# A change to a kernel

A Trainium2 kernel in Tile for eight cores. Each change is traced through the code before it is run; then its result is given, and at the end why.

## The inputs

From the reference program:

~~~python
D_MODEL = 2048
BATCH = 1
SEQ = 256
DEPTH = 1
MEM_LEN = 256
D_MIX = D_MODEL
POOL_WIDTH = D_MIX // 4
POOL_WINDOWS = (2, 4, 8, 16)
POOL_GROUPS = len(POOL_WINDOWS)
POOL_GROUP_DIM = POOL_WIDTH // POOL_GROUPS
MLA_V_DIM = 128
MLA_HEADS = (D_MIX // 2) // MLA_V_DIM
MLA_NOPE_DIM = 128
MLA_ROPE_DIM = 64
MLA_QK_DIM = MLA_NOPE_DIM + MLA_ROPE_DIM
Q_LORA_RANK = 512
KV_LORA_RANK = 256
X_HEADS = 4
X_WIDTH = D_MIX // 4
X_HEAD_DIM = X_WIDTH // X_HEADS
D_FF = 5632
CONV_WIDTH = 3
ROPE_THETA = 10000.0
NORM_EPS = 1e-6
Q_BLOCK = 128
IN_COLS = POOL_WIDTH + Q_LORA_RANK + KV_LORA_RANK + MLA_ROPE_DIM + X_WIDTH
IN_SPLITS = (
    POOL_WIDTH,
    POOL_WIDTH + Q_LORA_RANK,
    POOL_WIDTH + Q_LORA_RANK + KV_LORA_RANK,
    POOL_WIDTH + Q_LORA_RANK + KV_LORA_RANK + MLA_ROPE_DIM,
)
kernel_name = "hybrid_pool_mla_memxattn_convglu"
_drawn_inputs = setup_float32
def setup_float32(seed: int = 0) -> dict:
    key = jax.random.key(0)
    ks = jax.random.split(key, 24)
    f32 = jnp.float32
    L = DEPTH
    def nrm(k, shape, scale):
        return jax.random.normal(k, shape, f32) * scale
    def gain(k, n):
        return 1.0 + 0.02 * jax.random.normal(k, (L, n), f32)
    return {
        "x": nrm(ks[0], (BATCH, SEQ, D_MODEL), 1.0),
        "mem": nrm(ks[1], (BATCH, MEM_LEN, D_MODEL), 1.0),
        "g_mix": gain(ks[2], D_MODEL),
        "w_in": nrm(ks[3], (L, D_MODEL, IN_COLS), D_MODEL ** -0.5),
        "g_q_lat": gain(ks[4], Q_LORA_RANK),
        "w_q_up": nrm(ks[5], (L, Q_LORA_RANK, MLA_HEADS * MLA_QK_DIM), Q_LORA_RANK ** -0.5),
        "g_kv_lat": gain(ks[6], KV_LORA_RANK),
        "w_kv_up": nrm(ks[7], (L, KV_LORA_RANK, MLA_HEADS * (MLA_NOPE_DIM + MLA_V_DIM)), KV_LORA_RANK ** -0.5),
        "g_q_mla": gain(ks[8], MLA_QK_DIM),
        "g_k_mla": gain(ks[9], MLA_QK_DIM),
        "w_pool": nrm(ks[10], (L, POOL_GROUPS, POOL_GROUP_DIM, POOL_GROUP_DIM), POOL_GROUP_DIM ** -0.5),
        "pool_scale": 1.0 + 0.1 * jax.random.normal(ks[11], (L, POOL_WIDTH), f32),
        "g_mem": gain(ks[12], D_MODEL),
        "w_mem_kv": nrm(ks[13], (L, D_MODEL, 2 * X_WIDTH), D_MODEL ** -0.5),
        "g_q_x": gain(ks[14], X_HEAD_DIM),
        "g_k_x": gain(ks[15], X_HEAD_DIM),
        "w_o": nrm(ks[16], (L, D_MIX, D_MODEL), D_MIX ** -0.5),
        "g_ffn": gain(ks[17], D_MODEL),
        "w_gate": nrm(ks[18], (L, D_MODEL, D_FF), D_MODEL ** -0.5),
        "w_up": nrm(ks[19], (L, D_MODEL, D_FF), D_MODEL ** -0.5),
        "conv_w": nrm(ks[20], (L, CONV_WIDTH, D_FF), CONV_WIDTH ** -0.5),
        "conv_b": nrm(ks[21], (L, D_FF), 0.01),
        "w_down": nrm(ks[22], (L, D_FF, D_MODEL), D_FF ** -0.5),
    }
def setup_float32(seed=0):
    import zlib
    import numpy as np
    out = dict(_drawn_inputs(seed))
    spreads = {}
    factors = {'g_mix': 5.477,
     'g_q_lat': 8.0,
     'g_kv_lat': 8.0,
     'g_q_mla': 8.0,
     'g_k_mla': 8.0,
     'g_mem': 8.0,
     'g_q_x': 8.0,
     'g_k_x': 8.0,
     'g_ffn': 4.067,
     'conv_b': 26.708}
    for name, (base, spread) in spreads.items():
        noise = np.random.default_rng([zlib.crc32(name.encode()), seed]).standard_normal(out[name].shape)
        drawn = base * np.exp(spread * noise) if base else spread * noise
        out[name] = __import__('jax').numpy.asarray(drawn.astype(out[name].dtype))
    for name, factor in factors.items():
        out[name] = (out[name] * factor).astype(out[name].dtype)
    return out
def setup_inputs():
    return {k: jnp.asarray(v).astype(jnp.bfloat16) for k, v in setup_float32(0).items()}
~~~

## The kernel

This version passes the check below.

~~~python
import contextlib
import math
import numpy as np
import ml_dtypes
import concourse.bass as bass
from concourse import mybir
ACT = mybir.ActivationFunctionType
ALU = mybir.AluOpType
AX = mybir.AxisListType
BF = mybir.dt.bfloat16
F32 = mybir.dt.float32
F16 = mybir.dt.float16
EPS = 1e-6
ET = mybir.EngineType
GROUPS = [list(range(8))]
def input_shard_spec():
    a = ("core_a", "core_b", "hbm")
    return {
        "w_in": (None, None, a),
        "w_q_up": (None, None, a),
        "w_kv_up": (None, None, a),
        "w_pool": (None, ("core_a", "core_b"), None, "hbm"),
        "pool_scale": (None, a),
        "w_mem_kv": (None, None, a),
        "w_o": (None, None, a),
        "g_ffn": (None, a),
        "w_gate": (None, None, a),
        "w_up": (None, None, a),
        "conv_w": (None, None, a),
        "conv_b": (None, a),
        "w_down": (None, None, a),
    }
def _constants():
    bf = ml_dtypes.bfloat16
    tok = np.arange(256)
    band = np.zeros((4, 256, 256), np.float64)
    for g, w in enumerate((2, 4, 8, 16)):
        for t in range(256):
            lo = max(0, t - w + 1)
            band[g, lo : t + 1, t] += 1.0 / min(t + 1, w)
            band[g, t, t] -= 1.0
    band = band.reshape(4, 2, 128, 256).transpose(0, 2, 1, 3)
    inv = 1.0 / (10000.0 ** (np.arange(32, dtype=np.float32) / 32))
    ang = tok[:, None].astype(np.float32) * inv[None, :].astype(np.float32)
    cos, sin = np.cos(ang), np.sin(ang)
    c64 = np.concatenate([cos, cos], 1)
    s64 = np.concatenate([sin, sin], 1)
    cst = np.concatenate([c64.T, s64.T], 0)
    nat = 16.0 * np.stack([c64, s64], 1).reshape(2, 128, 2, 64).transpose(1, 0, 2, 3)
    ident = np.eye(128)
    q = np.arange(128)
    mask = np.where(q[None, :] <= q[:, None], 0.0, -1e30)
    cb = np.concatenate([ident, mask], 1)
    iskey = np.array([1.0, 1.0, 0.0, 0.0]).reshape(4, 1, 1) * np.ones((4, 128, 1))
    flag = np.concatenate([iskey, 1.0 - iskey], 2).astype(np.float32)
    band = band.reshape(4, 128, 512)
    return (
        np.ascontiguousarray(band).astype(np.float16),
        np.ascontiguousarray(cst).astype(np.float16),
        np.ascontiguousarray(nat).astype(np.float16),
        np.ascontiguousarray(cb).astype(bf),
        flag,
    )
def kernel(tc, ins, outs):
    nc = tc.nc
    band_np, cst_np, nat_np, cb_np, flag_np = _constants()
    flag_d = nc.inline_tensor(flag_np, "flag_const")
    band_d = nc.inline_tensor(band_np, "band_const")
    cst_d = nc.inline_tensor(cst_np, "cst_const")
    nat_d = nc.inline_tensor(nat_np, "nat_const")
    cb_d = nc.inline_tensor(cb_np, "cb_const")
    I = {k: (v[0] if k not in ("w_pool",) else v[0, 0]) for k, v in ins.items()}
    out = outs[0][0]
    with tc.sbuf_pool(name="w", bufs=1) as W, tc.psum_pool(name="ps", bufs=1) as PS:
        nsm = [0]
        early = contextlib.ExitStack()
        EP = early.enter_context(tc.sbuf_pool(name="early", bufs=1))
        def T(shape, dt, name):
            return W.tile(shape, dt, name=name)
        def col(name=None):
            nsm[0] += 1
            return W.tile([128, 1], F32, name=name or f"col{nsm[0]}")
        nc.scalar.preload_act_table_set("natural_log_exp_and_others")
        nhalf = W.tile([128, 4], F32, name="nhalf")
        nc.gpsimd.memset(nhalf[:], -0.5)
        consts = {}
        def const(v):
            if v not in consts:
                consts[v] = W.tile([128, 1], F32, name=f"const{len(consts)}")
                nc.gpsimd.memset(consts[v][:], v)
            return consts[v][:]
        for v in (256.0 * EPS, EPS / 256.0, 0.5 * EPS):
            const(v)
        def rsqrt(dst, src, scale, bias):
            nsm[0] += 1
            ln = W.tile([128, src.shape[-1]], F32, name=f"ln{nsm[0]}")
            nc.scalar.activation(
                ln[:], src, ACT.Ln, scale=scale, bias=const(bias) if isinstance(bias, float) else bias
            )
            nc.scalar.activation(dst, ln[:], ACT.Exp, scale=-0.5)
            return ln
        def pst(name, dt=F32):
            return PS.tile([128, 512 if dt == F32 else 1024], dt, tag="t", bufs=3, name=name)
        def psb(name):
            return PS.tile([128, 512], F32, tag="b", bufs=4, name=name)[:, 0:256]
        x_n = EP.tile([128, 2, 2048], BF, name="x_n")
        m_n = EP.tile([128, 2, 2048], BF, name="m_n")
        w_in = EP.tile([128, 16, 232], BF, name="w_in_s")
        cb = T([128, 256], BF, "cb")
        ident = cb[:, 0:128]
        maskb = cb[:, 128:256]
        idh = T([128, 128], F16, "idh")
        gm2 = T([128, 2, 16], BF, "gm2")
        z = T([128, 2, 8, 232], F16, "z")
        z_mine = T([128, 2, 232], F16, "z_mine")
        mkv = T([128, 8, 256], F16, "mkv")
        mkv_mine = T([128, 2, 128], F16, "mkv_mine")
        yA = T([128, 8, 256], BF, "yA")
        yA_mine = T([128, 256], BF, "yA_mine")
        yB = T([128, 8, 256], BF, "yB")
        yB_mine = T([128, 256], BF, "yB_mine")
        hT = [T([128, 8, 256], BF, f"hT{j}") for j in range(2)]
        h_mine = [T([128, 256], BF, f"h_mine{j}") for j in range(2)]
        st = T([128, 8, 2], F32, "st")
        st_mine = T([128, 2], F32, "st_mine")
        aT = [T([128, 8, 256], BF, f"aT{i}") for i in range(5)]
        a_mine = [T([128, 256], BF, f"a_mine{i}") for i in range(6)]
        aT5 = T([128, 4, 256], BF, "aT5")
        oT = hT
        o_mine = [T([128, 256], BF, f"o_mine{t}") for t in range(2)]
        shared = [z, mkv, yA, yB, *hT, st, *aT, aT5]
        with tc.collective(
            replica_groups=GROUPS, shared_outs=[s[:] for s in shared], sems=16
        ) as cc, tc.manual_schedule(
            engines={ET.PE, ET.Activation, ET.DVE, ET.Pool, ET.SP}
        ):
            sem_it = iter(cc.sems)
            def send(dst, src, acquire, repeat="R p f -> S p R f", sizes=None):
                s = next(sem_it)
                inc = cc.remote_dma_broadcast_einops(dst, src, remote_sem=s, repeat=repeat, sizes=sizes)
                cc.wait_inc(s, inc, acquire=[acquire])
            def gate(dma, after):
                tc.add_manual_dep(
                    dma.ins, after.ins.name,
                    mybir.DependencyInfo(mybir.DependencyClass.Sync, mybir.DependencyReason.DATA),
                    reason="keep the DMA queues free for the exchange",
                )
            ld = nc.sync.dma_start
            stg = T([64, 128], BF, "stg")
            nc.gpsimd.memset(stg[:], 0.0)
            stg2 = T([32, 128], BF, "stg2")
            nc.gpsimd.memset(stg2[:], 0.0)
            ld(out=x_n[:, 0, :], in_=I["x"][0:128, :])
            ld(out=cb[:], in_=cb_d[:, :])
            ld(out=gm2[:, 0, :], in_=I["g_mix"].rearrange("(p k) -> p k", k=16))
            ld(out=x_n[:, 1, :], in_=I["x"][128:256, :])
            w_inv = I["w_in"].rearrange("(p k) c -> p k c", k=16)
            ld(out=w_in[:, 0:8, :], in_=w_inv[:, 0:8, :])
            ld(out=w_in[:, 8:16, :], in_=w_inv[:, 8:16, :])
            ld(out=gm2[:, 1, :], in_=I["g_mem"].rearrange("(p k) -> p k", k=16))
            w_mem = EP.tile([128, 16, 128], BF, name="w_mem")
            ld(out=w_mem[:], in_=I["w_mem_kv"].rearrange("(p k) c -> p k c", k=16))
            ld(out=m_n[:, 0, :], in_=I["mem"][0:128, :])
            gkl = T([128, 2], BF, "gkl")
            ld(out=gkl[:], in_=I["g_kv_lat"].rearrange("(p k) -> p k", k=2))
            wkv = T([128, 2, 256], BF, "wkv")
            ld(out=wkv[:], in_=I["w_kv_up"].rearrange("(p k) c -> p k c", k=2))
            pid_sp = nc.sync.partition_id()
            h_sp = pid_sp // 2
            flag = T([128, 2], F32, "flag")
            ld(out=flag[:], in_=flag_d[bass.ds(h_sp, 1), :, :].rearrange("o p c -> (o p) c"))
            ld(out=stg2[0:1, :], in_=ins["g_q_mla"][:, 0:128])
            ld(out=stg2[1:2, :], in_=ins["g_k_mla"][:, 0:128])
            ld(out=stg2[5:6, 0:64], in_=ins["g_q_mla"][:, 128:192])
            ld(out=stg2[5:6, 64:96], in_=ins["g_q_mla"][:, 160:192])
            ld(out=stg2[5:6, 96:128], in_=ins["g_q_mla"][:, 128:160])
            ld(out=stg2[4:5, 0:64], in_=ins["pool_scale"][:, :])
            ld(out=stg2[2:3, :], in_=ins["g_q_x"][:, :])
            ld(out=stg2[3:4, :], in_=ins["g_k_x"][:, :])
            pid_pe = nc.tensor.partition_id()
            h_pe = pid_pe // 2
            v_pe = h_pe * 256 + 1024 + (pid_pe % 2) * 64
            onesb = T([128, 1], BF, "onesb")
            nc.gpsimd.memset(onesb[:], 1.0)
            onesf = T([128, 128], F32, "onesf")
            nc.gpsimd.memset(onesf[:], 1.0)
            warm = T([128, 128], BF, "warm")
            nc.vector.memset(warm[:], 0.0)
            pw = PS.tile([128, 512], F32, name="pw")
            def fill(n):
                for _ in range(n):
                    nc.tensor.matmul(pw[:, 0:128], warm[:], warm[:], start=True, stop=True)
            fill(28)
            def transposed(xn, t, nm, gain=None):
                xT = EP.tile([128, 16, 128], BF if gain is None else F16, tag="xT", bufs=2, name=f"{nm}T{t}")
                for half in range(2):
                    ps = pst(f"{nm}tp{t}{half}", BF)
                    for k in range(8):
                        nc.tensor.transpose(ps[:, k * 128 : k * 128 + 128], xn[:, t, half * 8 + k :: 16], ident)
                    hk = slice(half * 8, half * 8 + 8)
                    src = ps.rearrange("p (k t) -> p k t", k=8)
                    if gain is not None:
                        nc.vector.tensor_tensor(
                            xT[:, hk, :], src, gain[:, hk].unsqueeze(2).broadcast_to([128, 8, 128]), ALU.mult
                        )
                    elif half == 0 or t == 0:
                        nc.vector.tensor_copy(xT[:, hk, :], src)
                    else:
                        nc.scalar.activation(xT[:, hk, :], src, ACT.Copy)
                return xT
            nc.vector.tensor_copy(idh[:], ident)
            idf = T([128, 128], F32, "idf")
            nc.vector.tensor_copy(idf[:], ident)
            xTs, rss = [], []
            for t in range(2):
                scr = EP.tile([128, 2048], BF, tag="scr", bufs=1, name=f"xscr{t}")
                ms = col()
                nc.scalar.activation(scr[:], x_n[:, t, :], ACT.Square, scale=16.0 / math.sqrt(2048.0), accum_out=ms[:])
                rs = col()
                rsqrt(rs[:], ms[:], 1.0, 256.0 * EPS)
                rss.append(rs)
                xTs.append(transposed(x_n, t, "x", gm2[:, 0, :]))
            evz = []
            for t in range(2):
                ps = psb(f"zps{t}")
                for k in range(16):
                    nc.tensor.matmul(ps[:, 0:232], xTs[t][:, k, :], w_in[:, k, :], start=(k == 0), stop=(k == 15))
                evz.append(nc.scalar.activation(z_mine[:, t, :], ps[:, 0:232], ACT.Copy, scale=rss[t][:]))
                send(z[:, t], z_mine[:, t, :], z[:, t])
            def ldz(out, in_):
                gate(ld(out=out, in_=in_), evz[1])
            wq = T([128, 4, 192], BF, "wq")
            nat = T([128, 2, 2, 64], F16, "nat")
            ldz(nat[:], nat_d[:, :, :, :])
            gkr = T([128, 64], BF, "gkr")
            ldz(gkr[:], ins["g_k_mla"][:, 128:192].broadcast_to([128, 64]))
            ldz(wq[:], I["w_q_up"].rearrange("(p k) c -> p k c", k=4))
            gql = T([128, 4], BF, "gql")
            ldz(gql[:], I["g_q_lat"].rearrange("(p k) -> p k", k=4))
            cst = T([128, 256], F16, "cst")
            ldz(cst[:], cst_d[:, :])
            ldz(m_n[:, 1, :], I["mem"][128:256, :])
            band = T([128, 512], F16, "band")
            ldz(band[:], band_d[bass.ds(h_sp, 1), :, :].rearrange("o p c -> (o p) c"))
            wpool = T([128, 64], BF, "wpool")
            ldz(wpool[:], I["w_pool"])
            ldz(stg[48:50, :], I["g_ffn"].rearrange("(j p) -> j p", p=128))
            cw = I["conv_w"].rearrange("j c -> (j c)")
            ldz(stg[0:33, 0:64], cw.rearrange("(r c) -> r c", c=64))
            ldz(stg[0:32, 64:128], cw[64:2112].rearrange("(r c) -> r c", c=64))
            ldz(stg[33:44, 0:64], I["conv_b"].rearrange("(r c) -> r c", c=64))
            ldz(stg[33:43, 64:128], I["conv_b"][64:704].rearrange("(r c) -> r c", c=64))
            xr = T([128, 2, 256], BF, "xr")
            ldz(xr[:], I["x"][:, bass.ds(pid_sp * 256, 256)].rearrange("(t p) c -> p t c", p=128))
            wgu = T([128, 16, 2, 704], BF, "wgu")
            guc = []
            for c0, c1, kk in ((0, 256, 8), (256, 704, 4)):
                for s, nm in ((0, "w_gate"), (1, "w_up")):
                    src = I[nm].rearrange("(k p) c -> p k c", p=128)
                    for k in range(0, 16, kk):
                        guc.append((wgu[:, k : k + kk, s, c0:c1], src[:, k : k + kk, c0:c1]))
            ldz(*guc[0])
            w_memg = EP.tile([128, 16, 128], F16, name="w_memg")
            for k in range(0, 16, 4):
                nc.vector.tensor_tensor(
                    w_memg[:, k : k + 4, :], w_mem[:, k : k + 4, :],
                    gm2[:, 1, k : k + 4].unsqueeze(2).broadcast_to([128, 4, 128]), ALU.mult,
                )
            mTs, mrs = [], []
            mps2 = PS.tile([128, 512], F32, tag="b", bufs=4, name="mps")
            mps = [mps2[:, 0:256], mps2[:, 256:512]]
            msm = T([128, 2], F32, "msm")
            rsm = T([128, 2], F32, "rsm")
            ms2 = col()
            def mem_sq(t):
                scr = EP.tile([128, 2048], BF, tag="scr", bufs=1, name=f"mscr{t}")
                a = 16.0 / math.sqrt(2048.0)
                ms = msm[:, t : t + 1]
                if t == 0:
                    nc.scalar.activation(scr[:], m_n[:, t, :], ACT.Square, scale=a, accum_out=ms)
                else:
                    nc.scalar.activation(scr[:, 0:1024], m_n[:, t, 0:1024], ACT.Square, scale=a, accum_out=ms)
                    nc.vector.scalar_tensor_tensor(
                        scr[:, 1024:2048], m_n[:, t, 1024:2048], a * a, m_n[:, t, 1024:2048], ALU.mult, ALU.mult, accum_out=ms2[:]
                    )
                    nc.vector.tensor_tensor(ms, ms, ms2[:], ALU.add)
            def mem_up(t):
                for k in range(16):
                    nc.tensor.matmul(mps[t][:, 0:128], mTs[t][:, k, :], w_memg[:, k, :], start=(k == 0), stop=(k == 15))
            def mem_norm():
                sk, rk, fk = (T([128, 2], F32, n) for n in ("sk", "rk", "fk"))
                for t in range(2):
                    kscr = W.tile([128, 128], BF, name=f"kscr{t}")
                    nc.scalar.activation(
                        kscr[:], mps[t][:, 0:128], ACT.Square, scale=rsm[:, t : t + 1], accum_out=sk[:, t : t + 1]
                    )
                rsqrt(rk[:], sk[:], 1.0 / 128.0, EPS / 256.0)
                nc.vector.tensor_scalar(fk[:], rk[:], flag[:, 0:1], flag[:, 1:2], ALU.mult, ALU.add)
                for t in range(2):
                    ev = nc.vector.tensor_scalar(
                        mkv_mine[:, t, :], mps[t][:, 0:128], rsm[:, t : t + 1], fk[:, t : t + 1], ALU.mult, ALU.mult
                    )
                return ev
            fill(10)
            mem_sq(0)
            mTs.append(transposed(m_n, 0, "m"))
            wkvs = T([128, 2, 256], F16, "wkvs")
            for k in range(2):
                nc.vector.tensor_scalar(wkvs[:, k, :], wkv[:, k, :], gkl[:, k : k + 1], None, ALU.mult)
            cg = T([128, 2, 2, 64], F32, "cg")
            nc.gpsimd.tensor_tensor(cg[:], nat[:], gkr[:].unsqueeze(1).unsqueeze(1).broadcast_to([128, 2, 2, 64]), ALU.mult)
            wqs = T([128, 4, 256], F16, "wqs")
            def q_weights():
                for k in range(4):
                    nc.vector.tensor_scalar(wqs[:, k, 0:192], wq[:, k, :], gql[:, k : k + 1], None, ALU.mult)
                nc.vector.tensor_scalar(wqs[:, :, 192:224], wqs[:, :, 160:192], -1.0, None, ALU.mult)
                nc.vector.tensor_copy(wqs[:, :, 224:256], wqs[:, :, 128:160])
            stT = T([128, 52], F32, "stT")
            gqk = col("gqk")
            ggx = col("ggx")
            csg = T([128, 256], F32, "csg")
            st2 = T([128, 8], F32, "st2")
            def vectors():
                pstg = pst("pstg2", BF)
                nc.tensor.transpose(pstg[:, 0:8], stg2[0:8, :], cb[0:8, 0:8])
                nc.vector.tensor_copy(st2[:], pstg[:, 0:8])
                nc.vector.tensor_scalar(gqk[:], st2[:, 0:1], st2[:, 1:2], 0.0625, ALU.mult, ALU.mult)
                nc.vector.tensor_tensor(ggx[:], st2[:, 2:3], st2[:, 3:4], ALU.mult)
            def rope_table():
                nc.vector.tensor_scalar(csg[:], cst[:], st2[:, 5:6], 0.0625, ALU.mult, ALU.mult)
            def vectors2():
                pstg = pst("pstg", BF)
                nc.tensor.transpose(pstg[:, 0:52], stg[0:52, :], cb[0:52, 0:52])
                nc.vector.tensor_copy(stT[:], pstg[:, 0:52])
            zf = z.rearrange("p t r c -> p t (r c)")
            qT = T([128, 2, 256], F16, "qT")
            kT = T([128, 2, 256], F16, "kT")
            v_s = T([128, 2, 128], F16, "v_s")
            S192 = 1.0 / math.sqrt(192.0)
            D = [dict() for _ in range(2)]
            def scr2(name):
                return W.tile([128, 512], BF, tag="scr2", bufs=4, name=name)
            latb = T([128, 6, 256], F16, "lat")
            pqd = {}
            def q_sq():
                sql = pqd["sql"] = T([128, 4, 256], BF, "sql")
                nc.vector.tensor_tensor(sql[:], latb[:, 2:6, :], latb[:, 2:6, :], ALU.mult)
            def mla_lat(t):
                d, zt = D[t], zf[:, t, :]
                ps = pst(f"ztp{t}", F16)
                for k in range(2):
                    nc.tensor.transpose(ps[:, k * 128 : k * 128 + 128], zt[:, 1024 + k : 1280 : 2], idh[:])
                for k in range(4):
                    nc.tensor.transpose(ps[:, 256 + k * 128 : 384 + k * 128], zt[:, 512 + k : 1024 : 4], idh[:])
                lat = latb[:, :, t * 128 : t * 128 + 128]
                nc.vector.tensor_copy(lat[:, 0:2, :], ps[:, 0:256].rearrange("p (k t) -> p k t", k=2))
                msk = col()
                nc.scalar.activation(scr2(f"sk{t}")[:, 0:256], zt[:, 1024:1280], ACT.Square, scale=1.0 / 16.0, accum_out=msk[:])
                nc.vector.tensor_copy(lat[:, 2:6, :], ps[:, 256:768].rearrange("p (k t) -> p k t", k=4))
                if t == 1:
                    q_sq()
                msr = col()
                nc.scalar.activation(scr2(f"sr{t}")[:, 0:64], zt[:, 1280:1344], ACT.Square, scale=16.0 * S192, accum_out=msr[:])
                d["skv"], d["ask"], a, d["rea"] = col(), col(), col(), col()
                ln = rsqrt(d["skv"][:], msk[:], 1.0, EPS / 256.0)
                nc.scalar.activation(d["ask"][:], ln[:], ACT.Exp, scale=0.5)
                nc.vector.tensor_scalar(a[:], msk[:], EPS / 256.0, None, ALU.add)
                nc.vector.tensor_scalar(d["rea"][:], msr[:], EPS, a[:], ALU.add, ALU.mult)
                kr = zt[:, 1280:1344]
                ta = T([128, 64], F32, f"ta{t}")
                tb = T([128, 64], F32, f"tb{t}")
                nc.gpsimd.tensor_tensor(ta[:], kr, cg[:, t, 0, :], ALU.mult)
                nc.gpsimd.tensor_tensor(tb[:], kr, cg[:, t, 1, :], ALU.mult)
                kro = d["kro"] = T([128, 64], F32, f"kro{t}")
                nc.gpsimd.tensor_tensor(kro[:, 0:32], ta[:, 0:32], tb[:, 32:64], ALU.subtract)
                nc.gpsimd.tensor_tensor(kro[:, 32:64], ta[:, 32:64], tb[:, 0:32], ALU.add)
                d["lat"] = lat
            def mla_up(t):
                d, zt, lat = D[t], zf[:, t, :], D[t]["lat"]
                pkv = d["pkv"] = psb(f"pkv{t}")
                for k in range(2):
                    nc.tensor.matmul(pkv, lat[:, k, :], wkvs[:, k, :], start=(k == 0), stop=(k == 1))
                n2 = col()
                nc.scalar.activation(scr2(f"sn{t}")[:, 0:128], pkv[:, 0:128], ACT.Square, scale=S192, accum_out=n2[:])
                d["rkn"] = col()
                rsqrt(d["rkn"][:], n2[:], 1.0, d["rea"][:])
            def mla_q():
                pq = pqd["pq"] = PS.tile([128, 2, 256], F32, tag="b", bufs=4, name="pq")
                for s in range(2):
                    for k in range(4):
                        nc.tensor.matmul(
                            pq[:, s, :], wqs[:, k, s * 128 : s * 128 + 128], latb[:, 2 + k, :],
                            start=(k == 0), stop=(k == 3),
                        )
                sq = pqd["sq"] = T([128, 2, 256], BF, "sq")
            def mla_qs():
                nc.scalar.activation(pqd["sq"][:], pqd["pq"][:], ACT.Square)
            def mla_k(t):
                d = D[t]
                rkn = d["rkn"]
                kn = T([128, 256], F16, f"kn{t}")
                nc.vector.tensor_scalar(kn[:, 0:128], d["pkv"][:, 0:128], rkn[:], None, ALU.mult)
                nc.vector.tensor_scalar(
                    kn[:, 128:256].rearrange("p (a b) -> p a b", a=2),
                    d["kro"][:].unsqueeze(1).broadcast_to([128, 2, 64]), rkn[:], d["ask"][:], ALU.mult, ALU.mult,
                )
                pk = pst(f"pk{t}", F16)
                for s in range(2):
                    nc.tensor.transpose(pk[:, s * 128 : s * 128 + 128], kn[:, s * 128 : s * 128 + 128], idh[:])
                d["pk"] = pk
            def mla_kt(t):
                nc.vector.tensor_copy(
                    kT[:, :, t * 128 : t * 128 + 128], D[t]["pk"][:, 0:256].rearrange("p (s t) -> p s t", s=2)
                )
            def mla_v(t):
                nc.scalar.activation(v_s[:, t, :], D[t]["pkv"][:, 128:256], ACT.Copy, scale=D[t]["skv"][:])
            def mla_qt():
                nc.scalar.activation(qT[:, 0, :], pqd["pq"][:, 0, :], ACT.Copy, scale=gqk[:])
                nc.vector.tensor_tensor(qT[:, 1, :], pqd["pq"][:, 1, :], csg[:], ALU.mult)
            rqm = T([128, 2], F32, "rqm")
            def mla_qk():
                pq, sq = pqd["pq"], pqd["sq"]
                pss = pst("pss")
                for t in range(2):
                    tk = slice(t * 128, t * 128 + 128)
                    nc.tensor.matmul(pss[:, t : t + 1], sq[:, 0, tk], onesb[:], start=True, stop=False)
                    nc.tensor.matmul(pss[:, t : t + 1], sq[0:64, 1, tk], onesb[0:64], start=False, stop=True)
                    for k in range(4):
                        nc.tensor.matmul(
                            pss[:, 2 + t : 3 + t], pqd["sql"][:, k, tk], onesb[:], start=(k == 0), stop=(k == 3)
                        )
                eq = T([128, 2], F32, "eq")
                nc.vector.tensor_scalar(
                    eq[:], pss[:, 2:4], 192.0 / 256.0 / 512.0 * EPS, 192.0 / 65536.0 * EPS * EPS, ALU.mult, ALU.add
                )
                ln = T([128, 2], F32, "lnq")
                for t in range(2):
                    nc.scalar.activation(
                        ln[:, t : t + 1], pss[:, t : t + 1], ACT.Ln, scale=1.0 / 256.0, bias=eq[:, t : t + 1]
                    )
                nc.scalar.activation(rqm[:], ln[:], ACT.Exp, scale=-0.5)
            def softmax(d, psc, rq, nk, nm):
                mx = col()
                nc.vector.reduce_max(mx[:], psc[:, 0:nk], AX.X)
                nb = col()
                nc.vector.tensor_scalar(nb[:], mx[:], rq, -1.0, ALU.mult, ALU.mult)
                d["pe"] = T([128, 256], F16, f"pe{nm}")
                d["sm"] = col()
                nc.scalar.activation(d["pe"][:, 0:nk], psc[:, 0:nk], ACT.Exp, bias=nb[:], scale=rq, accum_out=d["sm"][:])
            def probs(d, nk, nm):
                rc = col()
                nc.vector.reciprocal(rc[:], d["sm"][:])
                pn = T([128, 256], F16, f"pn{nm}")
                nc.vector.tensor_scalar(pn[:, 0:nk], d["pe"][:, 0:nk], rc[:], None, ALU.mult)
                pp = d["pp"] = pst(f"pp{nm}", F16)
                for s in range(nk // 128):
                    nc.tensor.transpose(pp[:, s * 128 : s * 128 + 128], pn[:, s * 128 : s * 128 + 128], idh[:])
            def mla_sc(t):
                d, tk = D[t], slice(t * 128, t * 128 + 128)
                nk = (t + 1) * 128
                psc = psb(f"psc{t}")
                nc.tensor.matmul(psc[:, 0:nk], qT[:, 0, tk], kT[:, 0, 0:nk], start=True, stop=False)
                nc.tensor.matmul(psc[:, 0:nk], qT[:, 1, tk], kT[:, 1, 0:nk], start=False, stop=False)
                nc.tensor.matmul(psc[:, tk], ident, maskb, start=False, stop=True)
                softmax(d, psc, rqm[:, t : t + 1], nk, str(t))
            def mla_pv(t):
                d, tk = D[t], slice(t * 128, t * 128 + 128)
                nk = (t + 1) * 128
                pT = T([128, 2, 128], F16, f"pT{t}")
                nc.vector.tensor_copy(pT[:, 0 : t + 1, :], d["pp"][:, 0:nk].rearrange("p (s t) -> p s t", t=128))
                py = psb(f"py{t}")
                for s in range(t + 1):
                    nc.tensor.matmul(py[:, 0:128], v_s[:, s, :], pT[:, s, :], start=(s == 0), stop=(s == t))
                return nc.scalar.activation(yB_mine[:, tk], py[:, 0:128], ACT.Copy)
            def pool_a():
                pd = psb("pd")
                for t in range(2):
                    nc.tensor.matmul(
                        pd, zf[:, t, bass.ds(h_pe * 128, 128)], band[:, t * 256 : t * 256 + 256], start=(t == 0), stop=(t == 1)
                    )
                dT = T([128, 256], BF, "dT")
                nc.scalar.activation(dT[:], pd, ACT.Copy)
                return dT
            def pool_b(dT):
                pyp = psb("pyp")
                nc.tensor.matmul(pyp[0:64, :], wpool[:], dT[:], start=True, stop=True)
                nc.vector.tensor_scalar(yA_mine[0:64, :], pyp[0:64, :], st2[0:64, 4:5], 16.0, ALU.mult, ALU.mult)
            mf = mkv.rearrange("p r c -> p (r c)")
            qx = T([128, 256], F16, "qx")
            rqx = T([128, 2], F32, "rqx")
            kx = T([128, 256], F16, "kx")
            pxT = T([128, 2, 256], F16, "pxT")
            M = [dict() for _ in range(2)]
            def mem_q():
                pqx = pst("pqx", F16)
                for t in range(2):
                    nc.tensor.transpose(
                        pqx[:, t * 128 : t * 128 + 128], zf[:, t, bass.ds(h_pe * 128 + 1344, 128)], idh[:]
                    )
                sqx = scr2("sqx")
                nc.scalar.activation(sqx[:, 0:256], pqx[:, 0:256], ACT.Square)
                nc.vector.tensor_scalar(qx[:], pqx[:, 0:256], ggx[:], None, ALU.mult)
                pqs = pst("pqs")
                for n in range(2):
                    nc.tensor.matmul(
                        pqs[:, n : n + 1], sqx[:, n * 128 : n * 128 + 128], onesb[:], start=True, stop=True
                    )
                rsqrt(rqx[:], pqs[:, 0:2], 1.0, 0.5 * EPS)
            def mem_k():
                pkx = pst("pkx", F16)
                for t in range(2):
                    nc.tensor.transpose(pkx[:, t * 128 : t * 128 + 128], mf[:, bass.ds(h_pe * 256 + t * 128, 128)], idh[:])
                nc.vector.tensor_copy(kx[:], pkx[:, 0:256])
            def mem_sc(t):
                psc = psb(f"pscx{t}")
                nc.tensor.matmul(psc, qx[:, t * 128 : t * 128 + 128], kx[:], start=True, stop=True)
                softmax(M[t], psc, rqx[:, t : t + 1], 256, f"x{t}")
            def mem_p(t):
                nc.vector.tensor_copy(
                    pxT[:, :, t * 128 : t * 128 + 128], M[t]["pp"][:, 0:256].rearrange("p (s t) -> p s t", s=2)
                )
            def mem_v():
                pym = psb("pym")
                for s in range(2):
                    nc.tensor.matmul(pym[0:64, :], mf[:, bass.ds(v_pe + s * 128, 64)], pxT[:, s, :], start=(s == 0), stop=(s == 1))
                return nc.scalar.activation(yA_mine[64:128, :], pym[0:64, :], ACT.Copy, scale=16.0)
            fill(10)
            mla_lat(0)
            fill(4)
            mla_up(0)
            mla_lat(1)
            fill(4)
            mla_up(1)
            vectors()
            mem_up(0)
            mla_k(0)
            q_weights()
            mla_q()
            mla_k(1)
            rope_table()
            mla_qs()
            mla_kt(0)
            mla_qt()
            mla_kt(1)
            mem_sq(1)
            fill(8)
            mla_qk()
            mTs.append(transposed(m_n, 1, "m"))
            mem_up(1)
            mla_sc(0)
            mla_sc(1)
            mem_q()
            rsqrt(rsm[:], msm[:], 1.0, 256.0 * EPS)
            evm = mem_norm()
            send(mkv[:], mkv_mine.rearrange("p t f -> p (t f)"), mkv[:])
            early.close()
            mla_v(0)
            mla_v(1)
            dT = pool_a()
            fill(4)
            probs(D[0], 128, "0")
            probs(D[1], 256, "1")
            fill(6)
            mla_pv(0)
            mem_k()
            evb = mla_pv(1)
            send(yB[:], yB_mine[:], yB[:])
            mem_sc(0)
            mem_sc(1)
            pool_b(dT)
            fill(14)
            probs(M[0], 256, "x0")
            mem_p(0)
            fill(8)
            probs(M[1], 256, "x1")
            mem_p(1)
            fill(7)
            eva = mem_v()
            send(yA[:], yA_mine[:], yA[:])
            fill(4)
            vectors2()
            nc.scalar.preload_act_table_set("silu_and_others")
            def ldm(out, in_, after=None):
                gate(ld(out=out, in_=in_), after or evm)
            woA = T([128, 8, 256], BF, "woA")
            woB = T([128, 8, 256], BF, "woB")
            ldm(woB[:], I["w_o"][512:1536].rearrange("(r p) c -> p r c", p=128))
            ldm(woA[0:64], I["w_o"][0:512].rearrange("(r p) c -> p r c", p=64))
            ldm(woA[64:128], I["w_o"][1536:2048].rearrange("(r p) c -> p r c", p=64))
            ldm(*guc[1])
            for g in guc[2:4]:
                ldm(*g, after=eva)
            late = contextlib.ExitStack()
            LP = late.enter_context(tc.sbuf_pool(name="late", bufs=1, reuse_waits="tile"))
            wd = LP.tile([128, 5, 8, 256], BF, name="wd")
            wd5 = LP.tile([128, 4, 256], BF, name="wd5")
            x2 = [T([128, 256], F32, f"x2_{j}") for j in range(2)]
            pst_ = pst("pstat")
            sqs, po = [], []
            for j in range(2):
                cj = slice(j * 128, j * 128 + 128)
                po.append(psb(f"po{j}"))
                for t in range(2):
                    nc.tensor.matmul(po[j][:, t * 128 : t * 128 + 128], xr[:, t, cj], ident, start=(t == 0), stop=False)
                for r in range(8):
                    nc.tensor.matmul(po[j], woB[:, r, cj], yB[:, r, :], start=False, stop=False)
            fill(8)
            for j in range(2):
                cj = slice(j * 128, j * 128 + 128)
                for r in range(8):
                    nc.tensor.matmul(po[j], woA[:, r, cj], yA[:, r, :], start=False, stop=(r == 7))
                nc.vector.tensor_scalar(h_mine[j][:], po[j], stT[:, 48 + j : 49 + j], None, ALU.mult)
                send(hT[j][:], h_mine[j][:], hT[j][:])
                sq = T([128, 256], BF, f"sqo{j}")
                nc.scalar.activation(sq[:], po[j], ACT.Square)
                sqs.append(sq)
            for t in range(2):
                for j in range(2):
                    nc.tensor.matmul(
                        pst_[:, t : t + 1], sqs[j][:, t * 128 : t * 128 + 128], onesb[:], start=(j == 0), stop=(j == 1)
                    )
            evh = nc.vector.tensor_copy(st_mine[:], pst_[:, 0:2])
            send(st[:], st_mine[:], st[:])
            for j in range(2):
                nc.scalar.activation(x2[j][:], po[j], ACT.Copy)
            for g in guc[4:]:
                ldm(*g, after=evh)
            wdv = I["w_down"].rearrange("(r f) c -> r f c", r=8)
            for i in range(5):
                ldm(wd[:, i], wdv[:, i * 128 : i * 128 + 128, :].rearrange("r p c -> p r c"), after=evh)
            for r in range(8):
                ldm(wd5[r * 16 : r * 16 + 16], wdv[r, 640:704, :].rearrange("(i p) c -> p i c", p=16), after=evh)
            rb = T([128, 256], F32, "rb")
            x2n = T([128, 2, 256], F32, "x2n")
            def ffn_norm():
                ss = T([128, 2], F32, "ss")
                nc.vector.tensor_reduce(ss[:], st.rearrange("p r t -> p t r"), AX.X, ALU.add)
                mf_ = T([128, 2], F32, "mf_")
                nc.vector.tensor_scalar(mf_[:], ss[:], 1.0 / 2048.0, EPS, ALU.mult, ALU.add)
                rf = T([128, 2], F32, "rf")
                nc.gpsimd.tensor_tensor(rf[:], mf_[:], nhalf[:, 0:2], ALU.pow)
                prb = pst("prb")
                for t in range(2):
                    dg = T([128, 128], F32, f"dg{t}")
                    nc.vector.tensor_scalar(dg[:], idf[:], rf[:, t : t + 1], None, ALU.mult)
                    nc.tensor.matmul(prb[:, t * 128 : t * 128 + 128], onesf[:], dg[:], start=True, stop=True)
                nc.vector.tensor_copy(rb[:], prb[:, 0:256])
            def residual():
                for t in range(2):
                    pr = pst(f"pr{t}")
                    for j in range(2):
                        nc.tensor.transpose(pr[:, j * 128 : j * 128 + 128], x2[j][:, t * 128 : t * 128 + 128], idf[:])
                    nc.vector.tensor_copy(x2n[:, t, :], pr[:, 0:256])
            fill(10)
            wl = LP.tile([128, 16, 128], BF, name="wl")
            korder = [(j, r) for j in range(2) for r in range(8)]
            for i in range(6):
                np_ = 128 if i < 5 else 64
                if i < 5:
                    pg = psb(f"pg{i}")
                    pu = psb(f"pu{i}")
                    for s, p_ in ((0, pg), (1, pu)):
                        for n, (j, r) in enumerate(korder):
                            nc.tensor.matmul(
                                p_[:], wgu[:, 2 * r + j, s, i * 128 : i * 128 + 128], hT[j][:, r, :],
                                start=(n == 0), stop=(n == 15),
                            )
                    if i == 0:
                        ffn_norm()
                    if i == 1:
                        residual()
                    if i == 2:
                        for s in range(2):
                            nc.vector.tensor_copy(wl[:, :, s * 64 : s * 64 + 64], wgu[:, :, s, 640:704])
                    pu_ap = pu[:]
                else:
                    pg = psb(f"pg{i}")
                    for n, (j, r) in enumerate(korder):
                        nc.tensor.matmul(
                            pg[:], wl[:, 2 * r + j, :], hT[j][:, r, :], start=(n == 0), stop=(n == 15)
                        )
                    u5 = T([64, 256], F32, "u5")
                    nc.scalar.activation(u5[:], pg[64:128, :], ACT.Copy)
                    pu_ap = u5[:]
                gs = T([128, 258], BF, f"gs{i}")
                nc.gpsimd.memset(gs[:, 0:2], 0.0)
                w_c = [stT[0:np_, 11 * j + 2 * i : 11 * j + 2 * i + 1] for j in range(3)]
                b_c = stT[0:np_, 33 + 2 * i : 34 + 2 * i]
                nc.vector.tensor_tensor(gs[0:np_, 2:258], pg[0:np_, :], rb[0:np_, :], ALU.mult)
                c1 = LP.tile([128, 256], F32, tag="c1", bufs=2, name=f"c1_{i}")
                nc.vector.tensor_scalar(c1[0:np_], gs[0:np_, 2:258], w_c[2], b_c, ALU.mult, ALU.add)
                c2 = LP.tile([128, 256], F32, tag="c2", bufs=2, name=f"c2_{i}")
                nc.vector.scalar_tensor_tensor(c2[0:np_], gs[0:np_, 1:257], w_c[1], c1[0:np_], ALU.mult, ALU.add)
                c3 = LP.tile([128, 256], F32, tag="c3", bufs=2, name=f"c3_{i}")
                nc.vector.scalar_tensor_tensor(c3[0:np_], gs[0:np_, 0:256], w_c[0], c2[0:np_], ALU.mult, ALU.add)
                sl = LP.tile([128, 256], BF, tag="sl", bufs=2, name=f"sl{i}")
                nc.scalar.activation(sl[0:np_], c3[0:np_], ACT.Silu)
                sr = LP.tile([128, 256], BF, tag="sr", bufs=2, name=f"sr{i}")
                nc.vector.tensor_tensor(sr[0:np_], pu_ap, rb[0:np_, :], ALU.mult)
                nc.vector.tensor_tensor(a_mine[i][0:np_, :], sl[0:np_], sr[0:np_], ALU.mult)
                if i < 5:
                    send(aT[i][:], a_mine[i][:], aT[i][:])
                else:
                    send(aT5[:], a_mine[i][0:64, :], aT5[:], "R (i p) f -> S (R p) i f", {"i": 4})
            pdn = [psb(f"pdn{t}") for t in range(2)]
            for t in range(2):
                tk = slice(t * 128, t * 128 + 128)
                for i in range(5):
                    for r in range(8):
                        nc.tensor.matmul(pdn[t], aT[i][:, r, tk], wd[:, i, r, :], start=(i == 0 and r == 0), stop=False)
                for i in range(4):
                    nc.tensor.matmul(pdn[t], aT5[:, i, tk], wd5[:, i, :], start=False, stop=(i == 3))
                nc.vector.tensor_tensor(o_mine[t][:], pdn[t], x2n[:, t, :], ALU.add)
                send(oT[t][:], o_mine[t][:], oT[t][:])
                nc.sync.dma_start(out=out[tk, :], in_=oT[t].rearrange("p r c -> p (r c)"))
            late.close()
~~~

## The check

Each version is built for the chip and then run in the instruction-level simulator with its race detector on. The run must end, and the outputs must be finite and agree with the reference within bounds. A version can fail by a data race, a semaphore race, a deadlock, NaN or inf, wrong values, a read of memory that it has not written, or a refusal by the build. The simulator fills memory that was never written with NaN and refuses most reads of bytes that still belong to an earlier tile. Tile gives a tile its slot at its first write; tiles of one tag take their slots in the order in which the code first writes them, while other ready work may be reordered; a deadlock over slots is found when the kernel is built.

## Change 1, to the kernel above

~~~diff
--- before.py
+++ after.py
@@ -191,22 +191,24 @@
                 for _ in range(n):
                     nc.tensor.matmul(pw[:, 0:128], warm[:], warm[:], start=True, stop=True)
             fill(28)
+            def transposed_half(xn, t, half, xT, nm, gain=None):
+                ps = pst(f"{nm}tp{t}{half}", BF)
+                for k in range(8):
+                    nc.tensor.transpose(ps[:, k * 128 : k * 128 + 128], xn[:, t, half * 8 + k :: 16], ident)
+                hk = slice(half * 8, half * 8 + 8)
+                src = ps.rearrange("p (k t) -> p k t", k=8)
+                if gain is not None:
+                    nc.vector.tensor_tensor(
+                        xT[:, hk, :], src, gain[:, hk].unsqueeze(2).broadcast_to([128, 8, 128]), ALU.mult
+                    )
+                else:
+                    nc.vector.tensor_copy(xT[:, hk, :], src)
+            def xT_tile(t, nm, dt=BF):
+                return EP.tile([128, 16, 128], dt, tag="xT", bufs=2, name=f"{nm}T{t}")
             def transposed(xn, t, nm, gain=None):
-                xT = EP.tile([128, 16, 128], BF if gain is None else F16, tag="xT", bufs=2, name=f"{nm}T{t}")
+                xT = xT_tile(t, nm, BF if gain is None else F16)
                 for half in range(2):
-                    ps = pst(f"{nm}tp{t}{half}", BF)
-                    for k in range(8):
-                        nc.tensor.transpose(ps[:, k * 128 : k * 128 + 128], xn[:, t, half * 8 + k :: 16], ident)
-                    hk = slice(half * 8, half * 8 + 8)
-                    src = ps.rearrange("p (k t) -> p k t", k=8)
-                    if gain is not None:
-                        nc.vector.tensor_tensor(
-                            xT[:, hk, :], src, gain[:, hk].unsqueeze(2).broadcast_to([128, 8, 128]), ALU.mult
-                        )
-                    elif half == 0 or t == 0:
-                        nc.vector.tensor_copy(xT[:, hk, :], src)
-                    else:
-                        nc.scalar.activation(xT[:, hk, :], src, ACT.Copy)
+                    transposed_half(xn, t, half, xT, nm, gain)
                 return xT
             nc.vector.tensor_copy(idh[:], ident)
             idf = T([128, 128], F32, "idf")
@@ -271,19 +273,11 @@
             mps = [mps2[:, 0:256], mps2[:, 256:512]]
             msm = T([128, 2], F32, "msm")
             rsm = T([128, 2], F32, "rsm")
-            ms2 = col()
             def mem_sq(t):
                 scr = EP.tile([128, 2048], BF, tag="scr", bufs=1, name=f"mscr{t}")
                 a = 16.0 / math.sqrt(2048.0)
                 ms = msm[:, t : t + 1]
-                if t == 0:
-                    nc.scalar.activation(scr[:], m_n[:, t, :], ACT.Square, scale=a, accum_out=ms)
-                else:
-                    nc.scalar.activation(scr[:, 0:1024], m_n[:, t, 0:1024], ACT.Square, scale=a, accum_out=ms)
-                    nc.vector.scalar_tensor_tensor(
-                        scr[:, 1024:2048], m_n[:, t, 1024:2048], a * a, m_n[:, t, 1024:2048], ALU.mult, ALU.mult, accum_out=ms2[:]
-                    )
-                    nc.vector.tensor_tensor(ms, ms, ms2[:], ALU.add)
+                nc.scalar.activation(scr[:], m_n[:, t, :], ACT.Square, scale=a, accum_out=ms)
             def mem_up(t):
                 for k in range(16):
                     nc.tensor.matmul(mps[t][:, 0:128], mTs[t][:, k, :], w_memg[:, k, :], start=(k == 0), stop=(k == 15))
@@ -333,7 +327,7 @@
                 nc.tensor.transpose(pstg[:, 0:52], stg[0:52, :], cb[0:52, 0:52])
                 nc.vector.tensor_copy(stT[:], pstg[:, 0:52])
             zf = z.rearrange("p t r c -> p t (r c)")
-            qT = T([128, 2, 256], F16, "qT")
+            qT = [T([128, 256], F16, f"qT{n}") for n in range(2)]
             kT = T([128, 2, 256], F16, "kT")
             v_s = T([128, 2, 128], F16, "v_s")
             S192 = 1.0 / math.sqrt(192.0)
@@ -344,7 +338,7 @@
             pqd = {}
             def q_sq():
                 sql = pqd["sql"] = T([128, 4, 256], BF, "sql")
-                nc.vector.tensor_tensor(sql[:], latb[:, 2:6, :], latb[:, 2:6, :], ALU.mult)
+                nc.gpsimd.tensor_tensor(sql[:], latb[:, 2:6, :], latb[:, 2:6, :], ALU.mult)
             def mla_lat(t):
                 d, zt = D[t], zf[:, t, :]
                 ps = pst(f"ztp{t}", F16)
@@ -357,8 +351,6 @@
                 msk = col()
                 nc.scalar.activation(scr2(f"sk{t}")[:, 0:256], zt[:, 1024:1280], ACT.Square, scale=1.0 / 16.0, accum_out=msk[:])
                 nc.vector.tensor_copy(lat[:, 2:6, :], ps[:, 256:768].rearrange("p (k t) -> p k t", k=4))
-                if t == 1:
-                    q_sq()
                 msr = col()
                 nc.scalar.activation(scr2(f"sr{t}")[:, 0:64], zt[:, 1280:1344], ACT.Square, scale=16.0 * S192, accum_out=msr[:])
                 d["skv"], d["ask"], a, d["rea"] = col(), col(), col(), col()
@@ -374,6 +366,8 @@
                 kro = d["kro"] = T([128, 64], F32, f"kro{t}")
                 nc.gpsimd.tensor_tensor(kro[:, 0:32], ta[:, 0:32], tb[:, 32:64], ALU.subtract)
                 nc.gpsimd.tensor_tensor(kro[:, 32:64], ta[:, 32:64], tb[:, 0:32], ALU.add)
+                if t == 1:
+                    q_sq()
                 d["lat"] = lat
             def mla_up(t):
                 d, zt, lat = D[t], zf[:, t, :], D[t]["lat"]
@@ -415,8 +409,8 @@
             def mla_v(t):
                 nc.scalar.activation(v_s[:, t, :], D[t]["pkv"][:, 128:256], ACT.Copy, scale=D[t]["skv"][:])
             def mla_qt():
-                nc.scalar.activation(qT[:, 0, :], pqd["pq"][:, 0, :], ACT.Copy, scale=gqk[:])
-                nc.vector.tensor_tensor(qT[:, 1, :], pqd["pq"][:, 1, :], csg[:], ALU.mult)
+                nc.scalar.activation(qT[0][:], pqd["pq"][:, 0, :], ACT.Copy, scale=gqk[:])
+                nc.vector.tensor_tensor(qT[1][:], pqd["pq"][:, 1, :], csg[:], ALU.mult)
             rqm = T([128, 2], F32, "rqm")
             def mla_qk():
                 pq, sq = pqd["pq"], pqd["sq"]
@@ -459,8 +453,8 @@
                 d, tk = D[t], slice(t * 128, t * 128 + 128)
                 nk = (t + 1) * 128
                 psc = psb(f"psc{t}")
-                nc.tensor.matmul(psc[:, 0:nk], qT[:, 0, tk], kT[:, 0, 0:nk], start=True, stop=False)
-                nc.tensor.matmul(psc[:, 0:nk], qT[:, 1, tk], kT[:, 1, 0:nk], start=False, stop=False)
+                nc.tensor.matmul(psc[:, 0:nk], qT[0][:, tk], kT[:, 0, 0:nk], start=True, stop=False)
+                nc.tensor.matmul(psc[:, 0:nk], qT[1][:, tk], kT[:, 1, 0:nk], start=False, stop=False)
                 nc.tensor.matmul(psc[:, tk], ident, maskb, start=False, stop=True)
                 softmax(d, psc, rqm[:, t : t + 1], nk, str(t))
             def mla_pv(t):
@@ -534,6 +528,9 @@
             vectors()
             mem_up(0)
             mla_k(0)
+            mla_v(0)
+            mla_v(1)
+            mem_sq(1)
             q_weights()
             mla_q()
             mla_k(1)
@@ -542,20 +539,18 @@
             mla_kt(0)
             mla_qt()
             mla_kt(1)
-            mem_sq(1)
-            fill(8)
+            mTs.append(xT_tile(1, "m"))
+            transposed_half(m_n, 1, 0, mTs[1], "m")
             mla_qk()
-            mTs.append(transposed(m_n, 1, "m"))
-            mem_up(1)
+            transposed_half(m_n, 1, 1, mTs[1], "m")
             mla_sc(0)
             mla_sc(1)
+            mem_up(1)
             mem_q()
             rsqrt(rsm[:], msm[:], 1.0, 256.0 * EPS)
             evm = mem_norm()
             send(mkv[:], mkv_mine.rearrange("p t f -> p (t f)"), mkv[:])
             early.close()
-            mla_v(0)
-            mla_v(1)
             dT = pool_a()
             fill(4)
             probs(D[0], 128, "0")
~~~

### Trace

1. Hunks in order.
 - `transposed` is split into `transposed_half` (one `pst` tile of tag "t", 8 transposes, one eviction) and `xT_tile` (tag "xT", bufs 2). The ACT eviction of m's last half becomes a DVE copy.
 - `mem_sq`: `ms2` and the DVE half go; one ACT Square over 2048 columns fills `scr` and `msm[:, t]`.
 - `qT` becomes two [128,256] F16 tiles, used in `mla_qt` and `mla_sc`.
 - `q_sq` goes from DVE to Pool and moves behind the `kro` operations.
 - `mla_v(0)`, `mla_v(1)`, `mem_sq(1)` move up behind `mla_k(0)`.
 - `fill(8)` goes. m's second transpose splits around `mla_qk`; `mem_up(1)` moves behind `mla_sc(1)`.

2. Transpose helper. For x, `gain` is passed, dtype is F16 and the eviction is the same `tensor_tensor`. For m, the copy goes from a [128,1024] BF PSUM view to `xT[:, hk, :]`, BF, 8×128 on both sides. Halves 0 and 1 cover k = 0..7 and 8..15, so all 16 slices that `mem_up(1)` reads are written. The strided source `xn[:, t, half * 8 + k :: 16]` is unchanged. `mTs.append(xT_tile(1, "m"))` makes `mTs[1]`, since `mTs` already holds mT0. Both halves write that same object before `mem_up(1)`.

3. Tag "xT", 2 slots. First writes: xT0, xT1, mT0, mT1. mT0 takes the slot of xT0, whose last readers are the `zps0` matmuls. mT1 takes a slot after the `zps1` matmuls, or after `mem_up(0)` has read mT0. Every such reader precedes `transposed_half(m_n, 1, 0, ...)` in PE order, so no waiting cycle arises. The early `tile()` call means nothing before the first write.

4. Tag "t", 3 slots, in the new order: ztp0, ztp1, pstg2, pk0, pk1, mtp10, pss, mtp11, pqx, pqs. Could PE wait for a reader that sits behind PE's own later work? At pk1, only pk0 is certainly unread, until `mla_kt(0)`. At mtp10, `mla_kt(0)` and `mla_kt(1)` already precede it on DVE. At pss, mtp10 needs one DVE copy, which needs its own eight transposes and the slot for mT1 that step 3 covers. At mtp11, pss is read by `eq` on DVE and `Ln` on ACT, both coded before it. pqx follows with mtp11's copy already issued. At most three tiles are live, and each one's readers stand earlier in the code than the write that needs its slot.

5. Tag "b", 4 slots: zps0, zps1, pkv0, pkv1, mps, pq, psc0, psc1, pd. The first four fill the slots. mps and pq take those of zps0 and zps1, released by the `evz` evictions. For psc0, pq is finished after `mla_qt`. pkv0 and pkv1 are also finished, because `mla_v` and `mla_k` now both come before `mla_sc(0)`. psc1 has a further free slot, where formerly both pkv tiles were live until after `mem_norm`. mps stays live to `mem_norm`. Pressure falls.

6. `mla_v` earlier: are its operands there? `d["skv"]` is written by `rsqrt` inside `mla_lat(t)`, and `pkv` by `mla_up(t)`. Both calls precede `mla_k(0)`. The first reader of `v_s` is `mla_pv(0)`, far later. For bank sharing, ACT `mla_v(0)` and DVE `kn` both read pkv0's bank; the same holds for pkv1, with ACT now first and DVE second. Such same-bank accesses must be ordered, as the Trainium skill's PSUM page says that even two reads collide. Tile orders any two engines on one bank of a tensor. The resulting chain is DVE kn0, ACT v0, ACT v1, DVE kn1: acyclic.

7. `mem_sq(1)` earlier. ACT now waits there for `m_n[:, 1, :]`, whose load is `ldz(m_n[1])`, gated on `evz[1]`. `evz[1]` stands earlier on ACT. The loads before it on SP carry the same gate or none, so no cycle appears through ACT. The `scr` slot (bufs 1) was mscr0's, written by the same engine and never read. `accum_out=ms` with `ms = msm[:, 1:2]` is the form already used for t = 0, and the scale squared is 256/2048, equal to `a * a` in the removed code. The removed DVE add had no other consumer, and `ms2` is named nowhere else. `rsqrt(rsm[:], msm[:], ...)` follows both writes.

8. `qT` split. ACT writes `qT[0]`, DVE writes `qT[1]`, and `mla_sc` reads `qT[0][:, tk]` and `qT[1][:, tk]` at 128 columns each. No old indexing `qT[:, 0, tk]` remains. Does the split remove an order that was needed on pq's bank? Both engines read tile `pq`, which is one 2 KiB bank; the bank tracking from step 6 is per PSUM tensor and does not depend on the destination. The names qT0 and qT1 are new.

9. `q_sq` on Pool. Operands `latb[:, 2:6, :]` (F16) and `sql` (BF) are SBUF, so the ban on GpSimd in PSUM does not apply. The DVE copies writing `lat[:, 2:6, :]` for t = 0 and t = 1 precede it in the code and Tile adds the wait. Pool's preceding writes to `kro` share no bytes with `latb`, so the skill's warning about Q7 cores overtaking each other finds no dependency here. `pqd["sql"]` is set during `mla_lat(1)`, before `mla_qk` reads it on PE. The shape [128,4,256] matches on all three operands.

10. `mem_up(1)` after the scores. It writes columns 256:384 of the mps bank with `start=True` at k = 0, clearing the bits of the whole bank. The group at columns 0:128 ended with `stop` in `mem_up(0)`, and its data survives because only bits are cleared. Nothing accumulates onto it again. psc0 and psc1 are other banks. `mem_norm` reads both halves after `mem_up(1)`.

11. Sends and space. The order z0, z1, mkv, yB, yA is untouched, so the semaphores pair as before on all cores. `early.close()` still follows every use of EP tiles: the last are `mem_sq(1)`, both halves and `mem_up(1)`. SBUF does not grow. `fill(8)` only wrote `pw`, which nobody reads.

12. Weighing. No fault is found. The riskiest access is the reordered shared reading of pkv1 by ACT and then DVE; the per-bank tracking of tile `pkv1` closes it. Slot order stays acyclic and values are computed by the same formulas. The version is expected to pass.

Verdict before the run: it passes the check (chance of passing: 92 in 100).

### Result

The version passed the check.

## Why change 1 passed

A near version read memory that it had not written, or went out of bounds:

~~~text
concourse.bass_interp.WorkerFailure: Worker process crashed during simulation: 1 (exit code 1), 2 (exit code 1), 3 (exit code 1), 4 (exit code 1), 5 (exit code 1), 6 (exit code 1), 7 (exit code 1), 8 (exit code 1)
Worker 1 raised RuntimeError: Attempt to read data for sbuf tensor msm_347 (id: 74) accessed memory that's partially uninitialized
(The other workers' errors are in this exception's `raised`, and on stderr.)
~~~

From that version to this one:

~~~diff
--- before.py
+++ after.py
@@ -278,6 +278,5 @@
                 a = 16.0 / math.sqrt(2048.0)
                 ms = msm[:, t : t + 1]
-                if t == 0:
-                    nc.scalar.activation(scr[:], m_n[:, t, :], ACT.Square, scale=a, accum_out=ms)
+                nc.scalar.activation(scr[:], m_n[:, t, :], ACT.Square, scale=a, accum_out=ms)
             def mem_up(t):
                 for k in range(16):
~~~

The place that could most easily have broken is the second column of `msm`. `rsqrt(rsm[:], msm[:], 1.0, 256.0 * EPS)` reads both columns at once, so `mem_sq(0)` and `mem_sq(1)` must each write one.

The change removes the branch on `t` and with it the DVE half and the `ms2` add. What keeps the result right is the unconditional `nc.scalar.activation(scr[:], m_n[:, t, :], ACT.Square, scale=a, accum_out=ms)` with `ms = msm[:, t : t + 1]`. It writes column 0 at t = 0 and column 1 at t = 1. It squares all 2048 columns, so the sum equals, up to rounding, that of the two removed halves.

The near version kept `if t == 0:` without an else arm. There `mem_sq(1)` called `tile()` for `scr`, which takes no slot before a first write, formed `ms` and issued nothing. Column 1 stayed unwritten, and the only reader in the code is the `Ln` inside that `rsqrt`. The message names tensor `msm_347` as "partially uninitialized", which fits one column written out of two. It does not name the reading instruction, but no instruction other than that `Ln` reads `msm`.

The deciding rule comes from the check and the message: most reads of bytes never written are refused, this `Ln`'s among them. In the kernel before the change, the else arm wrote column 1.

The trace in hindsight. The forecast was right. Step 7 decided it: `accum_out=ms` with `ms = msm[:, 1:2]`, and `rsqrt(rsm[:], msm[:], ...)` "follows both writes". Step 12 picked the `pkv1` bank order as riskiest, which holds too, but the near run broke at `msm`, which step 7 had already closed. The pass settles for the checker that tags "t", "b" and "xT" give no slot cycle and that the `sql` written on Pool is ready when `mla_qk` reads it on PE; behaviour on a chip is not run.

To carry over. When a branch on a loop index is folded into one path, check that every index still writes its own column of a shared accumulator tile before an instruction reads the whole tile.
